# A change to a kernel

A Trainium2 kernel in raw Bass. Each change is traced through the code before it is run; then its result is given, and at the end why.

## The inputs

From the reference program:

~~~python
D_MODEL = 1024
BATCH = 1
SEQ = 512
DEPTH = 1
N_HEADS = 8
N_KV_HEADS = 2
HEAD_DIM = 64
GQA_GROUP = N_HEADS // N_KV_HEADS
ATTN_DIM = N_HEADS * HEAD_DIM
KV_DIM = N_KV_HEADS * HEAD_DIM
WINDOW = 128
ATTN_BLOCK = 128
ROT_DIM = HEAD_DIM // 4
ROPE_THETA = 500000.0
CONV_DIM = D_MODEL // 2
CONV_WIDTH = 3
SPLIT_SIZES = (ATTN_DIM, KV_DIM, KV_DIM, CONV_DIM, CONV_DIM, CONV_DIM, D_MODEL, D_MODEL)
PROJ_WIDTH = sum(SPLIT_SIZES)
SPLIT_POINTS = tuple(int(v) for v in np.cumsum(SPLIT_SIZES)[:-1])
N_GROUPS = 4
EXPERTS_PER_GROUP = 8
N_EXPERTS = N_GROUPS * EXPERTS_PER_GROUP
TOP_K = 2
D_FF_EXPERT = D_MODEL // 4
MOE_BLOCK = 128
NORM_EPS = 1e-6
MASK_VALUE = -1e30
DEPTH_2 = 2
GRID_W = 64
Q_BLOCK = 128
ROPE_THETA_2 = 10000.0
EPS = 1e-6
A_HEADS = 8
A_KV_HEADS = 2
B_HEADS = 8
B_Q_RANK = 384
B_KV_RANK = 256
B_NOPE = 64
B_ROPE = 32
B_V = 64
C_HEADS = 16
C_WIN_ROWS = 8
C_WIN_COLS = 16
D_FF = 4 * D_MODEL
A_Q = A_HEADS * HEAD_DIM
A_KV = A_KV_HEADS * HEAD_DIM
def setup_inputs(seed=0):
    out = dict(first_inputs(seed))
    for name, value in second_inputs(seed + 1).items():
        if name != "x":
            out[name + "_2"] = value
    return out
def setup_inputs(seed=0):
    import zlib
    import numpy as np
    out = dict(_drawn_inputs(seed))
    spreads = {}
    factors = {'q_norm_g': 7.567,
     'k_norm_g': 8.0,
     'attn_sink': 8.0,
     'b_router_group': 7.907,
     'b_router_expert': 5.142,
     'norm_mix_2': 4.155,
     'ev_a_q_norm_2': 8.0,
     'ev_a_k_norm_2': 8.0,
     'ev_b_q_norm_2': 8.0,
     'ev_b_kv_norm_2': 8.0,
     'od_rpb_2': 7.115}
    for name, (base, spread) in spreads.items():
        noise = np.random.default_rng([zlib.crc32(name.encode()), seed]).standard_normal(out[name].shape)
        drawn = base * np.exp(spread * noise) if base else spread * noise
        out[name] = __import__('jax').numpy.asarray(drawn.astype(out[name].dtype))
    for name, factor in factors.items():
        out[name] = (out[name] * factor).astype(out[name].dtype)
    return out
~~~

## The kernel

This version passes the check below. Parts that the changes do not touch are left out, as marked.

~~~python
from contextlib import ExitStack
import numpy as np
import concourse.bass as bass
from concourse import mybir
F = mybir.dt.float32
R = mybir.dt.float32r
I32 = mybir.dt.int32
U32 = mybir.dt.uint32
ALU = mybir.AluOpType
ACT = mybir.ActivationFunctionType
AX = mybir.AxisListType.X
T = 512
# ... lines 13 to 30 left out
def after(e, sem, n):
    if n > 0:
        e.wait_ge(sem, n)
# ... lines 34 to 53 left out
def program(nc, A):
    ctx = ExitStack()
    with ctx:
        def sem(name):
            return ctx.enter_context(nc.semaphore(name))
        def at(name, shape, dt, kb):
            return nc.alloc_sbuf_tensor_at(name, shape, dt, offset=BASE + int(kb * KB))
        banks = ctx.enter_context(nc.psum_tensor("bank", [128, 8, 512], F))
        bank = [banks[:, i, :] for i in range(8)]
# ... lines 63 to 65 left out
        whi = [at(f"whi{i}", [128, 1024], R, k) for i, k in enumerate((104, 112, 116))]
        wlo = [at(f"wlo{i}", [128, 1024], R, k) for i, k in enumerate((108, 120, 124))]
        ident = at("ident", [128, 128], F, 128)
# ... lines 69 to 77 left out
        bro = at("bro", [128, 36], F, 133.25)
        wr = at("wr", [128, 8, 36], F, 133.5)
        nsink = at("nsink", [128, 8], F, 134.625)
        GO = at("GO", [128, 4, 32], F, 134.75)
        fl = at("fl", [128, 1], F, 135.25)
        fli = at("fli", [1, 1], I32, 135.375)
        tok = at("tok", [128, 8, 2], F, 135.5)
        rbc = at("rbc", [128, T], F, 136)
        acc = at("acc", [128, T], F, 138)
        tm = [at(f"tm{i}", [128, T], F, 140 + 2 * i) for i in range(2)]
        rc, fcol, gslot, tslot = keep[:, 0:4], keep[:, 16:20], keep[:, 24:40], keep[:, 40:42]
        consts = ((ident, "c_ident"), (ones, "c_ones"), (bones, "c_bones"), (permB, "c_permB"), (triu, "c_triu"),
                  (io64, "c_io64"), (tok, "c_tok"), (bro, "b_router"), (wr, "w_router"))
        qF = at("qF", [128, 4, T], F, 144)
        kF = at("kF", [128, T], F, 152)
        vF = at("vF", [128, 4, 128], F, 154)
# ... lines 94 to 100 stand in the diff
        PTF = [[at("PTF0", [128, 5, 256], F, 174), at("PTF1", [128, 5, 256], F, 187.5)],
               [at("PTF2", [128, 5, 256], F, 192.5), at("PTF3", [128, 5, 256], F, 197.5)]]
        PbF = [at(f"PbF{i}", [128, 384], F, k) for i, k in enumerate((138, 139.5, 141, 142.5, 156, 157.5))]
        M1 = at("M1", [128, 2, 8, T], R, 144)
        gm = [at(f"gm{i}", [128, T], F, 176 + 2 * i) for i in range(8)]
        XG = at("XG", [128, 8, T], F, 176)
        g2 = vec[:, VEC_G2:VEC_G2 + 8]
        GU = [at(f"GU{i}", [128, 8, 512], F, k) for i, k in enumerate((64, 144, 16, 32, 80, 176, 112))]
        DN = [at(f"DN{i}", [128, 2, 1024], F, k) for i, k in enumerate((48, 56, 96, 104, 192, 168))]
        lgs = at("lgs", [36, T], F, 200)
        rows = [at(f"rows{b}", [128, D], F, 160 + 4 * b) for b in range(4)]
        onehot = at("onehot", [128, 8, CAP], F, 200)
        M = at("M", [128, 8, 3, NE], F, 136)
        hb = [at(f"hb{i}", [128, D], F, k) for i, k in enumerate((140, 164))]
        hT = at("hT", [128, 8, 128], F, 160)
        yb = [at(f"yb{i}", [128, D], F, k) for i, k in enumerate((136, 200))]
        hid = at("hid", [128, 256], F, 133.5)
        hidT = at("hidT", [128, 2, 128], F, 204)
        YG = [[at(f"YG{k}{b}", [128, D], F, n + 4 * b) for b in range(4)] for k, n in enumerate((144, 64))]
        place = at("place", [128, T], F, 205)
        pick = [at(f"pick{q}", [128, T], R, 192 + 2 * q) for q in range(2)]
        yhi, ylo = ([at(f"y{n}{q}", [128, D], R, k) for q, k in enumerate(ks)]
                    for n, ks in (("hi", (168, 164)), ("lo", (172, 160))))
# ... lines 124 to 134 left out
            return t
        L = small("L", 4, 36)
        best = {n: [small(n + c, 4, 1 if c in "mi" else w) for c in ("m", "d", "x", "i", "o")]
                for n, w in (("g", 4), ("u", 8), ("v", 8))}
        gd, gs, pg = small("gd", 4, 4), small("gs", 4, 1), small("pg", 4, 1)
        ei4, ein, e2, osum = small("ei4", 4, 4, 8), small("ein", 4, 8), small("e2", 4, 8), small("osum", 4, 8)
        dd, ex = small("dd", 4, 1), small("ex", 4, 1)
        AK, AS = small("AK", 2, 4, 32), small("AS", 4, 32)
        tmp, rr, ok = small("tmp", 2, 4, 32), small("rr", 2, 4), small("ok", 2, 4)
        dn, gt, gk, gov = small("dn", 4, 1), small("gt", 2, 4), small("gk", 2, 4), small("gov", 2, 4)
        flag = small("flag", 8)
        ropeA = at("ropeA", [128, 2, T], F, 156)
        ropeB = [at("ropeB0", [128, T], F, 160), at("ropeB1", [128, T], F, 204)]
        turnQ = [at(f"turnQ{i}", [128, T], F, 156 + 2 * i) for i in range(2)]
        qA = at("qA", [128, 4, T], F, 144)
        kA = at("kA", [128, T], F, 152)
# ... lines 151 to 157 stand in the diff
        PTA = [[at("PTA0", [128, 4, T], F, 162), at("PTA1", [128, 4, T], F, 170)],
               [at("PTA2", [128, 4, T], F, 26), at("PTA3", [128, 4, T], F, 34)]]
        PbA = [at(f"PbA{i}", [128, T], F, k) for i, k in enumerate((56, 58, 60, 62, 72, 138))]
        qB = [at(f"qB{i}", [128, T], F, k) for i, k in enumerate((16, 18, 20, 22, 24, 42, 44, 46))]
        kB = at("kB", [128, 8, T], F, 162)
        vB = at("vB", [128, 4, T], F, 144)
        PTB = [[at("PTB0", [128, 4, T], F, 26), at("PTB1", [128, 4, T], F, 34)],
               [at("PTB2", [128, 4, T], F, 188), at("PTB3", [128, 4, T], F, 196)]]
        PbB = [at(f"PbB{i}", [128, T], F, k) for i, k in enumerate((178, 180, 182, 184, 186, 204, 152, 154))]
        U = at("U", [128, 2, 8, T], R, 144)
        fu = [at(f"fu{i}", [128, T], F, 176 + 2 * i) for i in range(4)]
        qC = at("qC", [128, 8, T], F, 144)
        kC = at("kC", [128, 8, T], F, 160)
        vC = at("vC", [128, 4, D], F, 176)
        rb8 = at("rb8", [128, T], F, 196)
        bia = [at(f"bia{i}", [128, 896], F, 192 + 3.5 * i) for i in range(2)]
        PTC = [[at("PTC0", [128, 4, T], F, 48), at("PTC1", [128, 4, T], F, 56)],
               [at("PTC2", [128, 4, T], F, 64), at("PTC3", [128, 4, T], F, 72)]]
        PbC = [at(f"PbC{i}", [128, 384], F, k) for i, k in enumerate((199.25, 200.75, 202.25, 203.75, 205.25, 138, 139.5, 141))]
# ... lines 177 to 184 left out
        for n, (name, w) in enumerate(VECS):
# ... lines 186 to 224 left out
        s_hi, s_lo, s_tile, s_free = sem("split_hi"), sem("split_lo"), sem("tile_done"), sem("bank_freed")
        s_hhi, s_hlo, s_wr = sem("scaled_hi"), sem("scaled_lo"), sem("router_scaled")
        s_sq, s_acc, s_ssq, s_rexp, s_rbc = sem("squared"), sem("squares_added"), sem("square_sum"), sem("root_first"), sem("root")
        s_zsq, s_bones, s_hrt, s_hrt2, s_qn = sem("head_squared"), sem("head_sum"), sem("head_root"), sem("head_root2"), sem("head_normed")
        s_perm, s_cos, s_sin, s_rope = sem("turned"), sem("by_cos"), sem("by_sin"), sem("rotated")
        s_part = [sem(f"s_partners{i}") for i in range(2)]
        s_vt, s_vnat = sem("v_turned"), sem("v_natural")
# ... lines 232 to 257 left out
        def product(e, c, n, tiles):
            e.wait_ge(s_lo, c + 1)
            count = len(tiles)
            for k, (hi, lo) in enumerate(tiles):
# ... lines 262 to 284 left out
        def turn_four(e, out, src, idn, w=128):
            for b in range(4):
                last = e.transpose(out[:, b * w:(b + 1) * w], src(b), idn)
            return last
        def head_sum(e, i, g, s):
            e.wait_ge(s_zsq, g + 1)
            after(e, s_qn, g - 1)
            e.matmul(bank[4 + i % 2][:, :], bones[:, :], s[:, :], start=True, stop=True).then_inc(s_bones, 1)
        def heads_tensor(e, h, q, k, v, v_ready, ready, PT, Pb):
# ... lines 294 to 309 left out
            for t in range(h.end):
# ... lines 311 to 321 left out
                if u >= 0:
                    pi, b = h.step(u)
                    lo, hi = h.kbs[b]
                    for hd in range(2):
# ... lines 326 to 329 left out
                        for j in range(hi - lo):
                            last = e.transpose(out[:, j * 128:(j + 1) * 128], pb[:, j * 128:(j + 1) * 128], ident[:, :])
                        last.then_inc(s_tr, 1)
                    if pi:
                        values(pi - 1, (b,))
            yield h.end
            values(h.pairs - 1, range(4))
        def n_tiles(Hn):
            return [(Hn[:, 0, i, :], Hn[:, 1, i, :]) for i in range(8)]
        def tensor_front(e):
            n1 = n_tiles(H[0])
            products(e, (0,), (0,), n1, 0, 4, s_hlo, 0)
            products(e, (1,), (1,), n1, 0, 4, s_hlo, 0)
            products(e, (0, 1), (0, 1), n1, 4, 8, s_hlo, 0)
            product(e, 2, 2, n1)
            e.wait_ge(s_const, 144)
            square_sum(e, 0)
# ... lines 347 to 359 stand in the diff
                    e.wait_ge(s_free, 9)
            for t in heads_tensor(
                    e, hF, lambda pi, hd, b: qF[64 * hd:64 * hd + 64, pi, b * 128:(b + 1) * 128],
                    lambda pi, hd, lo, hi: kF[64 * hd:64 * hd + 64, lo * 128:hi * 128],
                    lambda pi, kb, hd: vF[:, kb, 64 * hd:64 * hd + 64], lambda pi: e.wait_ge(s_vnat, 1), ready, PTF, PbF):
                if t < hF.end:
                    c = 10 + t // 2
                    if t % 2 == 0:
                        e.wait_ge(s_free, c - 2 if c >= 12 else 8)
                    slices(e, c, conv_bank(c), n1, 4 * (t % 2), 4 * (t % 2) + 4)
                else:
                    e.wait_ge(s_mx, 32)
                    product(e, GATE + 1, 0, n1)
            at_tiles = [(attn_hi(k), attn_lo(k)) for k in range(4)]
            cv_tiles = [(conv_hi(k), conv_lo(k)) for k in range(4)]
            for i in range(8):
                for j, tiles in enumerate((n1, n1, cv_tiles, at_tiles)):
# ... lines 377 to 386 left out
                    after(e, s_free, max(c - 7, GATE + 1) if c > GATE + 6 else 0)
# ... lines 388 to 407 left out
            turn_four(e, bank[6], lambda b: lgs[:, b * 128:(b + 1) * 128], ident[0:36, 0:36], 36).then_inc(s_lg, 1)
            e.wait_ge(s_free, OUT1 + 8)
            for n in range(8):
                b, hf = n // 2, n % 2
                after(e, s_rows, n - 3)
                for k in range(4):
                    last = e.transpose(bank[n % 4][:, k * 128:(k + 1) * 128], X[:, 4 * hf + k, b * 128:(b + 1) * 128],
                                       ident[:, :])
# ... lines 416 to 434 left out
        def turn_rows_tensor(e, p):
            e.wait_ge(s_hb[p % 2], 16 * (p // 2 + 1))
            for hf in range(2):
# ... lines 438 to 441 left out
                for k in range(4):
                    i = 4 * hf + k
                    last = e.transpose(bank[hf][:, k * 128:(k + 1) * 128], hb[p % 2][:, i * 128:(i + 1) * 128], ident[:, :])
                last.then_inc(s_ht, 1)
        def tensor_experts(e, p0, p1):
            if p0 == 0:
                turn_rows_tensor(e, 0)
            for p in range(p0, p1):
# ... lines 450 to 453 left out
                after(e, s_hid, p - 1)
# ... lines 455 to 464 left out
                after(e, s_hidT, p)
                e.transpose(bank[4][:, 0:128], hid[:, 0:128], ident[:, :])
                e.transpose(bank[4][:, 128:256], hid[:, 128:256], ident[:, :]).then_inc(s_hidt, 1)
# ... lines 468 to 470 left out
                for h2 in range(2):
                    after(e, s_yv if h2 else s_ya, p)
# ... lines 473 to 477 left out
        def tensor_combine(e):
            for b, hf in ((0, 0), (1, 0), (0, 1), (1, 1), (2, 0), (2, 1), (3, 0), (3, 1)):
# ... lines 480 to 487 left out
                for i in range(4 * hf, 4 * hf + 4):
                    e.matmul(bank[i][:, b * 128:(b + 1) * 128], YG[0][b][:, i * 128:(i + 1) * 128], ident[:, :],
# ... lines 490 to 499 left out
        def tensor_rest(e):
# ... lines 501 to 506 left out
            for n in range(8):
                after(e, r_xg, n - 3)
                for k in range(4):
                    i = 4 * (n % 2) + k
                    last = e.transpose(ups[n % 4][:, k * 128:(k + 1) * 128], orow[n // 2][:, i * 128:(i + 1) * 128], ident[:, :])
                last.then_inc(r_xt, 1)
            e.wait_ge(r_xg, 8)
            for x in range(NE):
                s = x % 2
                e.wait_ge(r_dg, x + 1)
                after(e, r_hid, 2 * x)
                e.matmul(gate[:, :], ones[:, :], odg[:, :], start=True, stop=True).then_inc(r_gate, 1)
                e.wait_ge(r_w[s], 32 * (x // 2 + 1))
                for m in range(2):
                    for j in range(2):
                        after(e, r_took, 4 * (x - 1) + 2 * m + j + 1)
                        for k in range(8):
                            last = e.matmul(ups[2 * m + j][:, :], oGU[s][:, k, (2 * j + m) * 128:(2 * j + m + 1) * 128],
                                            XG[:, k, :], start=k == 0, stop=k == 7)
                        last.then_inc(r_mm, 1)
                e.wait_ge(r_hid, 2 * x + 2)
                for i in range(8):
                    n = (8 * x + i) % 3
                    after(e, r_add, 8 * x + i - 2)
                    for k in range(2):
                        last = e.matmul(outs[n][:, :], oDN[:, k, i * 128:(i + 1) * 128], oa[k][:, :],
                                        start=k == 0, stop=k == 1)
                    last.then_inc(r_down, 1)
            e.wait_ge(r_add, 8 * NE)
        def tensor_back(e):
            n3 = n_tiles(H[0])
            e.wait_ge(s_comb, 3)
            products(e, (58, 59, 60), (0, 1, 2), n3, 0, 8, s_hlo, 8)
            square_sum(e, 2)
            for i in range(5):
# ... lines 542 to 554 stand in the diff
                if pi == hd == b == 0:
                    e.wait_ge(s_rope, 10)
                    e.wait_ge(s_free, 67)
            for t in heads_tensor(
                    e, hA, lambda pi, hd, b: qA[64 * hd:64 * hd + 64, pi, b * 128:(b + 1) * 128],
                    lambda pi, hd, lo, hi: kA[64 * hd:64 * hd + 64, lo * 128:hi * 128],
                    lambda pi, kb, hd: vA[:, kb, 64 * hd:64 * hd + 64], lambda pi: e.wait_ge(s_vnat, 2), ready_a, PTA, PbA):
                if t in (0, 1):
                    if t == 0:
                        e.wait_ge(s_free, 66)
                    slices(e, 68, late_bank(68), n3, 4 * t, 4 * t + 4)
                if t in (2, 3, 4):
                    slices(e, ROT, late_bank(ROT), n3, 3 * t - 6, min(3 * t - 3, 8))
                if t == 4:
                    e.wait_ge(s_free, 69)
                    for a in range(2):
                        e.wait_ge(s_fsum, 2 + a)
# ... lines 572 to 600 left out
            for t in heads_tensor(
# ... lines 602 to 605 left out
                if t == 1:
                    e.wait_ge(s_lo, UV + 1)
                    for b, n in enumerate(UV_BANKS):
# ... lines 609 to 633 left out
            def value_tile(i):
                e.wait_ge(s_free, freed(QKV + 16 + i))
                after(e, s_vnat, i if i >= 2 else 0)
                turn_four(e, bank[4 + i % 2], lambda b: tm[i % 2][:, b * 128:(b + 1) * 128], ident[:, :]).then_inc(s_vt, 1)
# ... lines 638 to 667 left out
            def turn_out(b, hf):
                n = out_bank(b, hf)
                for k in range(4):
                    last = e.transpose(bank[n][:, k * 128:(k + 1) * 128], X[:, 4 * hf + k, b * 128:(b + 1) * 128], ident[:, :])
# ... lines 672 to 724 left out
        def split_hi(e, last):
            while act_split[0] <= min(last, END - 1):
# ... lines 727 to 729 left out
                after(e, s_tile, c - 2)
# ... lines 731 to 733 left out
                act_split[0] += 1
        def scale_hi(e, n, i, Hn, gname):
            e.activation(Hn[:, 0, i, :], X[:, i, :], ACT.Identity, bias=0.0, scale=col(gname, i)).then_inc(s_hhi, 1)
        def square(e, j, i):
            if i == 0:
                after(e, s_ssq, j)
                e.activation(acc[:, :], X[:, 0, :], ACT.Square).then_inc(s_sq, 1)
            else:
                after(e, s_acc, 7 * j + i - 2 if i > 2 else 7 * j)
                e.activation(tm[i % 2][:, :], X[:, i, :], ACT.Square).then_inc(s_sq, 1)
        def root(e, j, n, fine):
            e.wait_ge(s_ssq, j + 1)
            own_act.add(e.activation(rbc[:, :], bank[n][:, :], ACT.Ln, bias=col("eps"), scale=1.0 / D))
            e.wait_ge(own_act.sem, own_act.n)
            e.activation(rbc[:, :], rbc[:, :], ACT.Exp, scale=-0.5).then_inc(s_rexp if fine else s_rbc, 1)
            if fine:
# ... lines 750 to 764 stand in the diff
                src = bank[h.out_banks[pi % len(h.out_banks)]][:, :]
                e.wait_ge(s_pv, h.pair0 + pi + 1)
                e.copy(hi_out(pi), view(src) if view else src).then_inc(s_oh, 1)
            for t in range(h.end):
                if t < h.n:
                    pi, b = h.step(t)
                    lo, hi = h.kbs[b]
                    nk = (hi - lo) * 128
                    s = st[t % 4]
                    for hd in range(2):
                        pb = Pb[(2 * t + hd) % len(Pb)]
                        e.wait_ge(s_mx, h.unit0 + 2 * t + hd + 1)
                        if 2 * t >= len(Pb) and not h.mask:
                            e.wait_ge(s_tr, h.unit0 + 2 * t + hd + 1 - len(Pb))
                        src = pb if h.mask else bank[h.scores(t) + hd]
                        e.activation(pb[:, 0:nk], src[:, 0:nk], ACT.Exp, bias=s[:, hd:hd + 1],
# ... lines 781 to 799 left out
        def scalar_front(e):
# ... lines 801 to 812 left out
            head_square(e, 0, 0, ZF)
            for i in range(5):
                split_hi(e, 5 + i)
                if i < 4:
                    e.wait_ge(s_free, i + 2)
                    head_square(e, i + 1, i + 1, ZF)
                head_root(e, i, i, ZF, False)
# ... lines 820 to 870 left out
        def scalar_experts(e, p0, p1):
# ... lines 872 to 878 left out
            for p in range(p0, p1):
                e.wait_ge(s_up, p + 1)
                after(e, s_hidt, p)
                e.activation(hid[:, :], bank[2 + p % 2][:, 0:256], ACT.Silu).then_inc(s_silu, 1)
                e.wait_ge(s_dnm, 2 * p + 1)
                after(e, s_y[p % 2], 16 * (p // 2))
# ... lines 885 to 907 left out
        def scalar_back(e):
# ... lines 909 to 918 left out
            head_square(e, 0, 5, ZA)
            for i in range(5):
                split_hi(e, 63 + i)
                if i < 4:
                    e.wait_ge(s_free, 58 + i + 2)
                    head_square(e, i + 1, 5 + i + 1, ZA)
                head_root(e, i, 5 + i, ZA, True)
            def factor_in(i):
# ... lines 927 to 934 left out
                e.activation(dst[:, :], src, ACT.Square).then_inc(s_ch, 1)
# ... lines 936 to 939 left out
            for t in heads_scalar(e, hA, PTA, PbA, lambda i: H[1][:, 0, i, :]):
# ... lines 941 to 954 left out
                if t == hA.end:
                    for odd in range(2):
                        p0 = 0 if odd else 64
                        e.wait_ge(s_rope, 11)
# ... lines 959 to 1004 left out
        def ffn_scalar(e, f0, j, Hn, gname):
            root(e, j, 7, False)
            for q in range(4):
                for i in range(8):
# ... lines 1009 to 1014 left out
                    after(e, s_ulo, g - 1)
                    e.activation(b[:, :], a[:, :], ACT.Square).then_inc(s_usq, 1)
# ... lines 1017 to 1042 left out
            e.wait_ge(s_hhi, n + i + 1)
            e.scalar_tensor_tensor(Hn[:, 1, i, :], X[:, i, :], col(gname, i), Hn[:, 0, i, :].bitcast(F),
                                   ALU.mult, ALU.subtract).then_inc(s_hlo, 1)
        def add_square(e, j, i):
            if i:
                e.wait_ge(s_sq, 8 * j + i + 1)
                after(e, s_acc, 7 * j + i - 1)
                e.tensor_tensor(acc[:, :], acc[:, :], tm[i % 2][:, :], ALU.add).then_inc(s_acc, 1)
        def own(e, instruction):
            own_vec.add(instruction)
            e.wait_ge(own_vec.sem, own_vec.n)
        def newton(e, total, n, y2, y, out):
            own(e, e.scalar_tensor_tensor(y2[:, :], total[:, :], n * EPS, y2[:, :], ALU.add, ALU.mult))
            own(e, e.tensor_scalar(y2[:, :], y2[:, :], -0.5 / n, 1.5, ALU.mult, ALU.add))
            return e.tensor_tensor(out[:, :], y[:, :], y2[:, :], ALU.mult)
        def fine_root(e, k, n):
            e.wait_ge(s_rexp, 2 * k)
# ... lines 1060 to 1069 stand in the diff
            else:
                e.wait_ge(s_hrt, g + 1)
            e.scalar_tensor_tensor(m[:, :], z[:, :], col(gname), s[:, :], ALU.mult, ALU.mult).then_inc(s_qn, 1)
        def rotate(e, i, g, sin, z, s, out):
            e.wait_ge(s_part[i % 2], 64 * (i // 2 + 1 + (3 - i % 2 if g >= 5 else 0)))
            e.tensor_tensor(s[:, :], s[:, :], sin, ALU.mult).then_inc(s_sin, 1)
            add_rotated(e, g, z, s, out)
        def add_rotated(e, g, z, s, out):
            e.wait_ge(s_cos, g + 1)
            e.wait_ge(s_sin, g + 1)
            e.tensor_tensor(out, z[:, :], s[:, :], ALU.add).then_inc(s_rope, 1)
        def natural(e, n, g, out, w=128):
            e.wait_ge(s_vt, g + 1)
            e.tensor_copy(out, bank[n][:, 0:4 * w].rearrange("p (a b) -> p a b", b=w)).then_inc(s_vnat, 1)
        def heads_vector(e, h, PT, Pb, mask, mask_ready, lo_out, hi_in, view=None):
            def out(pi):
                src = bank[h.out_banks[pi % len(h.out_banks)]][:, :]
# ... lines 1087 to 1139 left out
        def residual(e, c, n):
            e.wait_ge(s_tile, c + 1)
            after(e, s_free, freed(c) - 1)
            i = n[1]
            e.tensor_tensor(X[:, i, :], X[:, i, :], bank[n[0]][:, :], ALU.add).then_inc(s_free, 1)
        def vector_front(e):
            e.wait_ge(s_vec, 16)
            own(e, e.tensor_scalar(nsink[:, :], vec[:, VEC["sink"]:VEC["sink"] + 8], -1.0, None, ALU.mult))
            own(e, e.tensor_scalar(col("akg"), col("akg"), 0.125, None, ALU.mult))
            for i in range(8):
                scale_lo(e, 0, i, H[0], "g1")
                if i in (0, 3, 6):
                    split_lo(e, i // 3)
            for i in range(8):
                add_square(e, 0, i)
            split_lo(e, 4)
            e.wait_ge(s_rbc, 1)
# ... lines 1157 to 1168 stand in the diff
            def conv_take(c):
                i, j = divmod(c - CONV, 3)
                u, (ta, tb, tc) = upad[i % 2], cf[3 * (i % 2):3 * (i % 2) + 3]
                src = bank[conv_bank(c)][:, :]
                e.wait_ge(s_tile, c + 1)
                if j == 0:
                    after(e, s_clo, i - 1)
                    e.tensor_tensor(ta[:, :], src, rbc[:, :], ALU.mult).then_inc(s_free, 1)
                elif j == 1:
                    e.tensor_tensor(tb[:, :], src, rbc[:, :], ALU.mult).then_inc(s_free, 1)
                    e.wait_ge(s_free, c + 1)
                    e.tensor_tensor(u[:, 1:T + 1], ta[:, :], tb[:, :], ALU.mult).then_inc(s_u, 1)
                else:
                    e.wait_ge(s_cv1, i + 1)
                    e.wait_ge(s_u, i + 1)
                    own(e, e.scalar_tensor_tensor(ta[:, :], u[:, 0:T], col("cv0", i), tc[:, :], ALU.mult, ALU.add))
                    own(e, e.scalar_tensor_tensor(tb[:, :], u[:, 2:T + 2], col("cv2", i), ta[:, :], ALU.mult, ALU.add))
                    e.tensor_tensor(tc[:, :], src, rbc[:, :], ALU.mult).then_inc(s_free, 1)
                    e.wait_ge(s_free, c + 1)
                    e.tensor_tensor(ta[:, :], tc[:, :], tb[:, :], ALU.mult).then_inc(s_cv, 1)
            def conv_rest(i):
                e.wait_ge(s_chi, i + 1)
                e.tensor_tensor(conv_lo(i), cf[3 * (i % 2)][:, :], conv_hi(i).bitcast(F), ALU.subtract).then_inc(s_clo, 1)
# ... lines 1192 to 1198 stand in the diff
                                  lambda pi, hd, b: None, attn_lo, attn_hi):
                if t == 0:
                    conv_rest(0)
                    conv_take(9)
                if t == 1:
                    natural(e, 5, 0, vF[:, :, :])
                if t in (6, 12):
                    conv_rest(t // 6)
                if t % 2 == 0 and 2 <= t <= 16:
                    conv_take(9 + t // 2)
                if t % 2:
                    split_lo(e, 12 + t // 2)
                if t == hF.end:
                    conv_rest(3)
                    split_lo(e, GATE + 3)
            for i in range(8):
# ... lines 1215 to 1221 left out
                after(e, s_mlo, i - 1)
                e.tensor_tensor(ga[:, :], bank[ng[0]][:, :], rbc[:, :], ALU.mult).then_inc(s_free, 1)
                e.wait_ge(s_tile, c + 2)
                e.tensor_tensor(gc[:, :], bank[ng[1]][:, :], rbc[:, :], ALU.mult).then_inc(s_free, 1)
# ... lines 1226 to 1328 left out
        def vector_experts(e, p0, p1):
            if p0 == 0:
                turn_rows_vector(e, 0)
            for p in range(p0, p1):
# ... lines 1333 to 1337 left out
                after(e, s_dnm, 2 * p)
                e.tensor_copy(hidT[:, :, :], bank[4][:, 0:256].rearrange("p (k q) -> p k q", q=128)).then_inc(s_hidT, 1)
                if p < NP - 1:
                    e.wait_ge(s_dnm, 2 * p + 2)
                    after(e, s_y[p % 2], 16 * (p // 2))
# ... lines 1343 to 1368 left out
        def vector_rest(e):
# ... lines 1370 to 1381 left out
            for x in range(NE):
                after(e, r_gate, x)
                for b in range(4):
                    last = e.tensor_scalar(odg[:, b * 128:(b + 1) * 128], ident[:, :], GO[:, b, x:x + 1], None, ALU.mult)
                last.then_inc(r_dg, 1)
                for m in range(2):
# ... lines 1388 to 1390 left out
                    after(e, r_down, 8 * x)
# ... lines 1392 to 1396 left out
                    settle(e.tensor_tensor(b[:, :], b[:, :], bank[0][:, :], ALU.mult))
                    e.wait_ge(r_silu, 2 * x + m + 1)
                    e.tensor_tensor(a[:, :], a[:, :], b[:, :], ALU.mult).then_inc(r_hid, 1)
                for i in range(8):
                    e.wait_ge(r_down, 8 * x + i + 1)
                    after(e, r_add, 8 * x + i)
                    e.tensor_tensor(X[:, i, :], X[:, i, :], bank[5 + (8 * x + i) % 3][:, :], ALU.add).then_inc(r_add, 1)
            e.wait_ge(r_add, 8 * NE)
        def vector_back(e):
            for i in range(6, 8):
                scale_lo(e, 8, i, H[0], "gm0")
            for i in range(8):
                add_square(e, 2, i)
            split_lo(e, 63)
            fine_root(e, 1, 7)
            e.wait_ge(s_rbc, 3)
# ... lines 1413 to 1424 stand in the diff
                e.scalar_tensor_tensor(CH[:, 1, i, :], bank[late_bank(c)][:, :], col("bg", i), CH[:, 0, i, :].bitcast(F),
                                       ALU.mult, ALU.subtract).then_inc(s_free, 1)
                if i not in (0, 3):
                    a = 0 if i < 3 else 1
                    after(e, s_fsum, 1 if i == 2 else 0)
                    e.tensor_tensor(facc[a][:, :], facc[a][:, :], tm[i % 2][:, :], ALU.add).then_inc(s_fsum, 1)
            def factor_root(a, step):
                w = (384, 256)[a]
                if step == 0:
                    e.wait_ge(s_froot, a + 1)
                    own(e, e.tensor_tensor(r2[:, :], fq[a][:, :], fq[a][:, :], ALU.mult))
                elif step == 1:
                    own(e, e.scalar_tensor_tensor(r2[:, :], facc[a][:, :], w * EPS, r2[:, :], ALU.add, ALU.mult))
                elif step == 2:
                    own(e, e.tensor_scalar(r2[:, :], r2[:, :], -0.5 / w, 1.5, ALU.mult, ALU.add))
                elif step == 3:
                    own(e, e.tensor_tensor(fq[a][:, :], fq[a][:, :], r2[:, :], ALU.mult))
                else:
                    e.tensor_tensor(fq[a][:, :], fq[a][:, :], rbc[:, :], ALU.mult).then_inc(s_frdy, 1)
# ... lines 1444 to 1450 stand in the diff
                    split_lo(e, ROT)
                if t == 1:
                    natural(e, 5, 1, vA[:, :, :])
                    factor_take(3)
                if t in (2, 3):
                    split_lo(e, ROT + t - 1)
                if t == 3:
                    factor_take(4)
                if t == 4:
                    own(e, e.tensor_tensor(r2[:, :], rbc[:, :], rbc[:, :], ALU.mult))
                if t == 5:
                    e.wait_ge(s_tile, ROT + 1)
                    e.tensor_tensor(KR[:, :], bank[late_bank(ROT)][:, :], rbc[:, :], ALU.mult).then_inc(s_free, 1)
                    for a in range(2):
                        e.wait_ge(s_fac, a + 1)
                        e.tensor_tensor(facc[a][:, :], bank[2 + a][:, :], r2[:, :], ALU.mult).then_inc(s_fmean, 1)
# ... lines 1467 to 1518 left out
            own(e, e.tensor_scalar(rb8[:, :], rbc[:, :], 0.125, None, ALU.mult))
            def value_take(i):
                e.wait_ge(s_tile, QKV + 16 + i + 1)
                after(e, s_vnat, i + 1 if i >= 2 else 0)
                n = 7 if i == 7 else i % 4
                e.tensor_tensor(blocked(tm[i % 2][:, :]), by_row(bank[n][:, :]), by_row(rbc[:, :]),
# ... lines 1525 to 1527 left out
            for i in range(23):
# ... lines 1529 to 1534 left out
                if i < 16:
                    dst = (qC if i < 8 else kC)[:, i % 8, :]
                    e.wait_ge(s_tile, c + 1)
                    e.tensor_tensor(blocked(dst), by_row(bank[i % 4][:, :]), by_row((rb8 if i < 8 else rbc)[:, :]),
# ... lines 1539 to 1571 left out
        def ffn_vector(e, f0, j, Hn, gname, n):
            e.wait_ge(s_rbc, j + 1)
            for q in range(4):
                for i in range(8):
# ... lines 1576 to 1580 left out
                    after(e, s_usq, g - 1)
                    e.scalar_tensor_tensor(a[:, :], bank[i % 4][:, :], 0.0, rbc[:, :], ALU.max, ALU.mult).then_inc(s_free, 1)
# ... lines 1583 to 1590 left out
                            scale_lo(e, n, i, Hn, gname)
                        if Hn is not None or i < 7:
                            add_square(e, j + 1, i)
        def rotate_cos(e, i, g, cos, m, z):
            e.wait_ge(s_qn if g < 10 else s_free, g + 1 if g < 10 else ROT + 1)
            e.tensor_tensor(z[:, :], m[:, :], cos, ALU.mult).then_inc(s_cos, 1)
        def heads_pool(e, h, Pb):
            for t in range(h.n):
                lo, hi = h.kbs[h.step(t)[1]]
                nk = (hi - lo) * 128
                e.wait_ge(s_rs, h.step0 + t + 1)
                for hd in range(2):
                    pb = Pb[(2 * t + hd) % len(Pb)]
                    e.tensor_scalar(pb[:, 0:nk], pb[:, 0:nk], st[t % 4][:, 4 + hd:5 + hd], 1.0, ALU.mult,
                                    ALU.mult).then_inc(s_nm, 1)
                yield t
        def gpsimd_front(e):
# ... lines 1608 to 1614 stand in the diff
            e.memset(hb[0][:, :], 0.0).then_inc(s_zset, 1)
            e.wait_ge(s_zset, 2)
            e.wait_ge(s_hrow, 64)
            e.wait_ge(s_idx, 2)
            gather(e, 0)
            e.memset(hb[1][:, :], 0.0).then_inc(s_zset, 1)
            e.wait_ge(s_zset, 3)
            gather(e, 1)
        def gather(e, p):
            e.indirect_dma_start(
                out=hb[p % 2][:, :], out_offset=None, in_=A["hrow"],
                in_offset=bass.IndirectOffsetOnAxis(ap=idx[:, 0, p:p + 1], axis=0), bounds_check=T - 1,
                oob_is_err=False).then_inc(s_hb[p % 2], 16)
        def gpsimd_experts(e):
            e.wait_ge(s_zero, 128)
            for p in range(NP):
                if p + 2 < NP:
                    e.wait_ge(s_ht, 2 * p + 2)
                    gather(e, p + 2)
                if p + 2 >= NP:
                    continue
                e.wait_ge(s_ya, p + 1)
                e.wait_ge(s_yv, p + 1)
                e.indirect_dma_start(
                    out=A["ybuf"], out_offset=bass.IndirectOffsetOnAxis(ap=idx[:, 1, p:p + 1], axis=0),
                    in_=yb[p % 2][:, :], in_offset=None, bounds_check=2 * T - 1, oob_is_err=False).then_inc(s_y[p % 2], 16)
            e.wait_ge(s_flag, 1)
        def gpsimd_combine(e):
            low(e, 0, 0)
            low(e, 0, 1)
            for b in range(2):
                e.wait_ge(s_yg[b], 32)
                for hf in range(2):
                    add_both(e, b, hf).then_inc(s_wp, 1)
# ... lines 1649 to 1655 stand in the diff
                    rotate_cos(e, 1, 10, ropeB[0][:, :], KR, tm[0])
            for h, Pb in ((hB, PbB), (hC, PbC)):
                for t in heads_pool(e, h, Pb):
                    pass
        chunks = [(A["w1_in"][i], 8, 128) for i in range(6)]
        chunks += [(A["w1_conv"][i], 8, 128) for i in range(12)]
        for i in range(8):
            chunks += [(A["w1_ga"][i], 8, 128), (A["w1_gc"][i], 8, 128), (A["w1_cp"][i], 4, 128), (A["w1_ap"][i], 4, 128)]
        chunks += [(A["w1_out"][i], 8, 128) for i in range(8)]
        chunks += [(A["w2_in"][i], 8, 128) for i in range(6)] + [(A["w2_c"][i], 8, 128) for i in range(5)]
        chunks += [(A["w2_kr"][0], 8, 128)] + [(A["w2_uq"][i], 3, 128) for i in range(8)]
        chunks += [(A["w2_uk"][i], 2, 128) for i in range(4)] + [(A["w2_uv"], 2, 512)]
        chunks += [(A["w2_evo"][i], 8, 128) for i in range(8)]
        for l in range(2):
            if l:
                chunks += [(A["w2_qkv"][i], 8, 128) for i in range(24)] + [(A["w2_odo"][i], 8, 128) for i in range(8)]
            for q in range(4):
                chunks += [(A[f"w_up{l}"][8 * q + i], 8, 128) for i in range(8)]
                chunks += [(A[f"w_down{l}"][8 * q + i], 8, 128) for i in range(8)]
        xT = A["xT"].rearrange("p (k t) -> p k t", t=T)
        sent = [0]
        def load(e, last):
            while sent[0] <= min(last, END - 1):
                c = sent[0]
                ap, kt, m = chunks[c]
                if c < IN2 or c >= IN2 + 6:
                    after(e, s_lo, c - 5)
                elif c == IN2:
                    e.wait_ge(s_dnm, 2 * NP - 4)
                e.dma_start(raw[c % 6][:, 0:kt * m], ap).then_inc(s_raw[c % 6], 16)
# ... lines 1686 to 1692 stand in the diff
        def load_gu(e, x):
            e.dma_start(GU[x % 7][:, :, :], A["w_gu"][x].rearrange("p (k n) -> p k n", n=512)).then_inc(s_gu[x % 7], 16)
        def load_half(e, x, hf, landed):
            e.dma_start(GU[x % 7][:, 4 * hf:4 * hf + 4, :],
                        A["w_gu"][x].rearrange("p (k n) -> p k n", n=512)[:, 4 * hf:4 * hf + 4, :]).then_inc(landed, 16)
        def load_dn(e, x):
            e.dma_start(DN[x % 6][:, :, :], A["w_dn"][x].rearrange("p (k n) -> p k n", n=1024)).then_inc(s_dn[x % 6], 16)
        def sync_front(e):
            e.dma_start(vec[:], A["vec"]).then_inc(s_vec, 16)
            for i in range(8):
                e.dma_start(X[:, i, :], xT[:, i, :]).then_inc(s_x[i], 16)
                if i % 3 == 0:
                    load(e, i // 3)
            for tile, name in consts:
                src = A[name]
                if name == "w_router":
                    src = src.rearrange("p (k n) -> p k n", n=36)
# ... lines 1710 to 1713 left out
            e.dma_start(ropeF[:, :, :], A["c_ropeF"].rearrange("p (a t) -> p a t", a=2)).then_inc(s_tab, 16)
            e.dma_start(maskF[:, :], A["c_maskF"]).then_inc(s_tab, 16)
            for i in range(5):
                load(e, 9 + i)
                partners(e, i, i, ZF, 8)
# ... lines 1719 to 1777 left out
        def sync_rest(e):
# ... lines 1779 to 1782 left out
            for x in range(NE):
                s = x % 2
                after(e, r_down, 8 * (x - 1))
# ... lines 1786 to 1788 left out
                after(e, r_down, 8 * x)
                e.dma_start(oDN[:, :, :], A["w_dn"][x].rearrange("p (k n) -> p k n", n=1024)).then_inc(r_w[s], 16)
            e.wait_ge(r_add, 8 * NE)
        def sync_back(e):
            e.wait_ge(s_comb, 8)
            e.dma_start(ropeA[:, :, :], A["c_ropeA"].rearrange("p (a t) -> p a t", a=2)).then_inc(s_tab, 16)
            for i in range(5):
                load(e, 67 + i)
                partners(e, i, 5 + i, ZA, 32)
            load(e, LOWC + 10)
            e.wait_ge(s_rope, 10)
# ... lines 1800 to 1857 left out
VECS = [("eps", 1), ("g1", 8), ("g2", 8), ("gm0", 8), ("gf0", 8), ("gm1", 8), ("gf1", 8), ("gfin", 8),
        ("qg", 1), ("kg", 1), ("aqg", 1), ("akg", 1), ("sink", 8), ("cv0", 4), ("cv1", 4),
        ("cv2", 4), ("cvb", 4), ("bg", 5)]
A_HEAD = np.r_[0:16, 32:48, 16:32, 48:64]
def tables():
# ... lines 1863 to 1909 left out
    for i, p in enumerate((64, 0)):
# ... lines 1911 to 1917 left out
def layout(v):
# ... lines 1919 to 1990 left out
    for n, s in (("qg", "q_norm_g"), ("kg", "k_norm_g"), ("aqg", "ev_a_q_norm_2"), ("akg", "ev_a_k_norm_2")):
        g = arr(s)[0]
        if n in ("aqg", "akg"):
# ... lines 1994 to 2022 left out
~~~

## The check

Each version is built for the chip and then run in the instruction-level simulator with its race detector on. The run must end, and the outputs must be finite and agree with the reference within bounds. A version can fail by a data race, a semaphore race, a deadlock, NaN or inf, wrong values, a read of memory that it has not written, or a refusal by the build. The simulator fills memory that was never written with NaN and refuses most reads of bytes that still belong to an earlier tile. The race detector takes semaphore waits and drains, with what follows from them, as order. Queue order serves between TensorE's matmuls and transposes, except in the row-tile case below; on another engine it does not order a compute instruction's write after an earlier compute instruction's read, whatever the distance. It also counts as data races, when nothing orders them, two engines on one PSUM bank and 32-partition quadrant, reads included; two matmuls from different row tiles of one tiling mode into one bank and quadrant; and two Pool instructions in which different Q7 cores both read or both write the same 16 partitions, the cores being counted from each operand's start partition. A wait on an engine's compute instruction covers its earlier compute instructions. Most reads of SBUF or PSUM bytes last written under another tensor's name are refused, padding included.

## Change 1, to the kernel above

~~~diff
--- before.py
+++ after.py
@@ -94,7 +94,8 @@
         ropeF = at("ropeF", [128, 2, T], F, 156)
         maskF = at("maskF", [128, 384], F, 160)
         zero = at("zero", [128, 1024], F, 203)
-        ZF = [[at(f"q{n}{i}", [128, T], F, k + 2 * i) for i in range(2)] for n, k in (("z", 188), ("s", 192), ("n", 196))]
+        ZF = [[at(f"q{n}{i}", [128, T], F, k) for i, k in enumerate(ks)]
+              for n, ks in (("z", (188, 190, 179)), ("s", (192, 194, 181)), ("n", (196, 198)))]
         upad = [at(f"upad{i}", [128, T + 2], F, 183 + 2.25 * i) for i in range(2)]
         cf = [at(f"cf{i}", [128, T], F, 162 + 2 * i) for i in range(6)]
         H1 = H[1][:, :, :, :].rearrange("p a k t -> p (a k) t")
@@ -151,7 +152,8 @@
         vA = at("vA", [128, 4, 128], F, 154)
         CH = at("CH", [128, 2, 5, T], R, 182)
         KR = at("KR", [128, T], F, 202)
-        ZA = [[at(f"w{n}{i}", [128, T], F, k + 2 * i) for i in range(2)] for n, k in (("z", 162), ("s", 166), ("n", 170))]
+        ZA = [[at(f"w{n}{i}", [128, T], F, k) for i, k in enumerate(ks)]
+              for n, ks in (("z", (162, 164, 174)), ("s", (166, 168, 176)), ("n", (170, 172)))]
         facc = [at(f"facc{i}", [128, T], F, 76 + 2 * i) for i in range(2)]
         r2 = at("r2", [128, T], F, 74)
         fq = [at(f"fq{i}", [128, T], F, 178 + 2 * i) for i in range(2)]
@@ -347,13 +349,13 @@
             for i in range(5):
                 after(e, s_free, i)
                 product(e, 3 + i, (3 + i) % 4, n1)
-                head_sum(e, i, i, ZF[1][i % 2])
+                head_sum(e, i, i, ZF[1][i % 3])
             e.wait_ge(s_free, 5)
             product(e, 8, conv_bank(8), n1)
             e.wait_ge(s_free, 7)
             product(e, 9, conv_bank(9), n1)
             e.wait_ge(s_qn, 4)
-            turn_four(e, bank[5], lambda b: ZF[0][1][:, b * 128:(b + 1) * 128], ident[:, :]).then_inc(s_vt, 1)
+            turn_four(e, bank[5], lambda b: ZF[0][2][:, b * 128:(b + 1) * 128], ident[:, :]).then_inc(s_vt, 1)
             def ready(pi, hd, b):
                 if pi == hd == b == 0:
                     e.wait_ge(s_rope, 5)
@@ -542,13 +544,13 @@
                 if i:
                     e.wait_ge(s_free, 58 + i)
                 product(e, 61 + i, (3 + i) % 4, n3)
-                head_sum(e, i, 5 + i, ZA[1][i % 2])
+                head_sum(e, i, 5 + i, ZA[1][i % 3])
             e.wait_ge(s_free, 63)
             product(e, 66, late_bank(66), n3)
             e.wait_ge(s_free, 65)
             product(e, 67, late_bank(67), n3)
             e.wait_ge(s_qn, 9)
-            turn_four(e, bank[5], lambda b: ZA[0][1][:, b * 128:(b + 1) * 128], ident[:, :]).then_inc(s_vt, 1)
+            turn_four(e, bank[5], lambda b: ZA[0][2][:, b * 128:(b + 1) * 128], ident[:, :]).then_inc(s_vt, 1)
             cq = [(CH[:, 0, k, :], CH[:, 1, k, :]) for k in range(3)]
             ckv = [(CH[:, 0, k, :], CH[:, 1, k, :]) for k in range(3, 5)]
             def ready_a(pi, hd, b):
@@ -750,15 +752,16 @@
                 e.wait_ge(s_rexp, 1 if j == 2 else 3)
                 e.activation(acc[:, :], rbc[:, :], ACT.Square).then_inc(s_rexp, 1)
         def head_square(e, i, g, Z):
-            e.activation(Z[1][i % 2][:, :], Z[0][i % 2][:, :], ACT.Square).then_inc(s_zsq, 1)
+            e.activation(Z[1][i % 3][:, :], Z[0][i % 3][:, :], ACT.Square).then_inc(s_zsq, 1)
         def head_root(e, i, g, Z, fine):
-            s = Z[1][i % 2]
+            s = Z[1][i % 3]
             e.wait_ge(s_bones, g + 1)
             own_act.add(e.activation(s[:, :], bank[4 + i % 2][:, :], ACT.Ln, bias=col("eps"), scale=1.0 / 64))
             e.wait_ge(own_act.sem, own_act.n)
             e.activation(s[:, :], s[:, :], ACT.Exp, scale=-0.5).then_inc(s_hrt, 1)
             if fine:
                 e.wait_ge(s_hrt, g + 1)
+                e.wait_ge(s_rope, g - 1)
                 e.activation(Z[2][i % 2][:, :], s[:, :], ACT.Square).then_inc(s_hrt2, 1)
         def heads_scalar(e, h, PT, Pb, hi_out, view=None):
             def out(pi):
@@ -1060,10 +1063,10 @@
             newton(e, bank[n], D, acc, rbc, rbc).then_inc(s_rbc, 1)
         def head_in(e, c, i, g, Z, n):
             e.wait_ge(s_tile, c + 1)
-            after(e, s_rope, g - 1)
-            e.tensor_tensor(Z[0][i % 2][:, :], bank[n][:, :], rbc[:, :], ALU.mult).then_inc(s_free, 1)
+            after(e, s_rope, g - 2)
+            e.tensor_tensor(Z[0][i % 3][:, :], bank[n][:, :], rbc[:, :], ALU.mult).then_inc(s_free, 1)
         def head_scale(e, i, g, Z, gname, fine):
-            z, s, m = (t[i % 2] for t in Z)
+            z, s, m = Z[0][i % 3], Z[1][i % 3], Z[2][i % 2]
             if fine:
                 e.wait_ge(s_hrt2, g - 4)
                 own(e, newton(e, bank[4 + i % 2], 64, m, s, s))
@@ -1157,12 +1160,12 @@
             head_in(e, 0, 0, 0, ZF, 0)
             for i in range(5):
                 split_lo(e, 5 + i)
+                head_in(e, i + 1, i + 1, i + 1, ZF, (i + 1) % 4)
+                head_scale(e, i, i, ZF, "qg" if i < 4 else "kg", False)
                 if i >= 1:
                     if i == 1:
                         e.wait_ge(s_tab, 32)
-                    rotate(e, i - 1, i - 1, ropeF[:, 1, :], ZF[0][(i - 1) % 2], ZF[1][(i - 1) % 2], qF[:, i - 1, :])
-                head_in(e, i + 1, i + 1, i + 1, ZF, (i + 1) % 4)
-                head_scale(e, i, i, ZF, "qg" if i < 4 else "kg", False)
+                    rotate(e, i - 1, i - 1, ropeF[:, 1, :], ZF[0][(i - 1) % 3], ZF[1][(i - 1) % 3], qF[:, i - 1, :])
             for i in range(2):
                 own(e, e.memset(upad[i][:, 0:1], 0.0))
                 own(e, e.memset(upad[i][:, T + 1:T + 2], 0.0))
@@ -1192,7 +1195,7 @@
             conv_take(6)
             conv_take(7)
             split_lo(e, 10)
-            rotate(e, 4, 4, ropeF[:, 1, :], ZF[0][0], ZF[1][0], kF[:, :])
+            rotate(e, 4, 4, ropeF[:, 1, :], ZF[0][1], ZF[1][1], kF[:, :])
             conv_take(8)
             split_lo(e, 11)
             for t in heads_vector(e, hF, PTF, PbF, lambda hd, b: maskF[:, 128 if b == 0 else 0:256 if b == 3 else 384],
@@ -1413,12 +1416,12 @@
             head_in(e, 58, 0, 5, ZA, 0)
             for i in range(5):
                 split_lo(e, 61 + i + 2)
+                head_in(e, 59 + i, i + 1, 6 + i, ZA, (i + 1) % 4)
+                head_scale(e, i, 5 + i, ZA, "aqg" if i < 4 else "akg", True)
                 if i >= 1:
                     if i == 1:
                         e.wait_ge(s_tab, 64)
-                    rotate(e, i - 1, 5 + i - 1, ropeA[:, 1, :], ZA[0][(i - 1) % 2], ZA[1][(i - 1) % 2], qA[:, i - 1, :])
-                head_in(e, 59 + i, i + 1, 6 + i, ZA, (i + 1) % 4)
-                head_scale(e, i, 5 + i, ZA, "aqg" if i < 4 else "akg", True)
+                    rotate(e, i - 1, 5 + i - 1, ropeA[:, 1, :], ZA[0][(i - 1) % 3], ZA[1][(i - 1) % 3], qA[:, i - 1, :])
             def factor_take(i):
                 c = LOWC + i
                 e.wait_ge(s_ch, 2 * i + 2)
@@ -1444,7 +1447,7 @@
             for i in range(3):
                 split_lo(e, LOWC + i + 2)
                 if i == 2:
-                    rotate(e, 4, 9, ropeA[:, 1, :], ZA[0][0], ZA[1][0], kA[:, :])
+                    rotate(e, 4, 9, ropeA[:, 1, :], ZA[0][1], ZA[1][1], kA[:, :])
                 factor_take(i)
             for t in heads_vector(e, hA, PTA, PbA, None, None, lambda i: H[1][:, 1, i, :], lambda i: H[1][:, 0, i, :]):
                 if t == 0:
@@ -1608,7 +1611,7 @@
             e.memset(zero[:, :], 0.0).then_inc(s_zset, 1)
             e.wait_ge(s_tab, 32)
             for i in range(5):
-                rotate_cos(e, i, i, ropeF[:, 0, :], ZF[2][i % 2], ZF[0][i % 2])
+                rotate_cos(e, i, i, ropeF[:, 0, :], ZF[2][i % 2], ZF[0][i % 3])
             for t in heads_pool(e, hF, PbF):
                 pass
             e.wait_ge(s_acc, 14)
@@ -1649,7 +1652,7 @@
         def gpsimd_back(e):
             e.wait_ge(s_tab, 64)
             for i in range(5):
-                rotate_cos(e, i, 5 + i, ropeA[:, 0, :], ZA[2][i % 2], ZA[0][i % 2])
+                rotate_cos(e, i, 5 + i, ropeA[:, 0, :], ZA[2][i % 2], ZA[0][i % 3])
             for t in heads_pool(e, hA, PbA):
                 if t == 5:
                     e.wait_ge(s_tabB, 32)
@@ -1686,7 +1689,7 @@
                 sent[0] += 1
         def partners(e, i, g, Z, n):
             e.wait_ge(s_qn, g + 1)
-            m, s = Z[2][i % 2], Z[1][i % 2]
+            m, s = Z[2][i % 2], Z[1][i % 3]
             for p in (0, 64):
                 e.dma_start(s[p:p + n, :], m[p + n:p + 2 * n, :]).then_inc(s_part[i % 2], 16)
                 e.dma_start(s[p + n:p + 2 * n, :], m[p:p + n, :]).then_inc(s_part[i % 2], 16)
~~~

### Trace

1. The diff in order.
 - ZF gains a third z (179) and a third s (181); n stays at 196 and 198. ZA gains z at 174 and s at 176.
 - Tensor front and back: `head_sum` reads `[1][i % 3]`; the v transposes read `[0][2]`.
 - ScalarE: `head_square` and `head_root` use `i % 3`; the fine branch gains `e.wait_ge(s_rope, g - 1)`.
 - VectorE: `head_in` waits `s_rope` g-2 instead of g-1 and writes `i % 3`; `head_scale` takes z and s by 3, m by 2; both loops run head_in, head_scale, then rotate(i-1); the last rotates use slot 1.
 - GPSIMD and sync: `rotate_cos` writes z by 3 and `partners` writes s by 3.

2. Addresses, front. A [128,512] F tile is 2 KiB per partition. z2 is 179–181 and s2 is 181–183. PTF0 is 5·256·4 = 5 KiB from 174, ending at 179 exactly. upad0 begins at 183. cf ends at 174, and gm and XG come later. The printed front tensors touch neither new range. Some allocations are in left-out lines and cannot be checked.

3. Addresses, back. z2 is 174–176 and s2 is 176–178. fq0 begins at 178, ropeA ends at 160, and CH begins at 182. PTA1 is 170–178 and covers both new tiles. Older names there are ylo0 (172–176) and GU5 (176–192), both read by TensorE. head_in for c=60 waits `s_tile` 61, a later TensorE completion that covers those reads. The square into s2 waits on the head_in's `s_free`. Each tile is wholly written before any read, so no stale name is read.

4. Slot indices. Heads 0..4 and v=5 take slots 0,1,2,0,1,2. Head 4 is slot 1, as both final rotates say, and v is slot 2, as both `turn_four` calls say. m stays by 2, and `rotate_cos` and `partners` agree with that.

5. Can head_in overwrite a live z? In front trip i, head_in writes g=i+1 and waits `s_rope` ≥ i-1. The slot held head i-2, whose rotate makes s_rope i-1. For i=2 it waits 1, and head 0's rotate ran in trip 1. For i=4 it waits 3, meaning head 2 is rotated, and v takes slot 2. That rotate had waited `s_cos`, so the Pool write is also behind it. Closed, and the wait is met by an earlier VectorE instruction, so no stall arises.

6. Can ScalarE overwrite a live s? `head_square(i+1)` waits `s_free` i+2, raised by head_in(i+1), which itself waited for rotate(i-2). That rotate waited `s_part` for the partner DMAs into the same s. The slot's former head is exactly i-2. In the back, `s_free` 58+i+2 belongs to head_in with g=6+i, which waited s_rope 4+i: five front rotates plus i-1 back ones, again rotate(i-2). Closed.

7. m has only two slots, and rotate now follows head_scale. Does head_scale(i) in front write m while head i-2 is still read? Its readers are the Pool cosine product and the partner DMAs. rotate(i-2) ends trip i-1, having waited `s_part` at full count and `s_cos`. For i=2, rotate(0) ran in trip 1 before head_scale(2). Closed by VectorE's own executed waits.

8. In the back ScalarE writes m before VectorE does. The old ordering came through head_in's stronger wait, which is now gone. The new line waits s_rope g-1: for i=2, g=7, it is 6, rotate(0) of the back; for i=4 it is 8, rotate(2). i=0 and i=1 wait 4 and 5, already met. The readers of m[i%2] from head i-2 are covered by that rotate's s_part and s_cos waits. Closed.

9. Does that new wait form a cycle? ScalarE in head_root(i) waits for rotate(i-2), the end of vector trip i-1. That needs head_scale(i-1), hence head_root(i-1), already issued, and head_in(i), which needs a tile. VectorE head_scale(i) then waits `s_hrt2` i+1. No arrow returns to head_root(i) from rotate(i-2).

10. Does the reorder stall anything else? Front trip i: head_in(i+1) needs s_tile i+2. For i=0 and i=1 those are products 1 and 2; from i=2 it is the product of tensor trip i-2. head_scale(i) needs s_bones i+1, from head_sum(i), behind product 3+i (needs s_lo 4+i and s_free i) and s_qn i-1. VectorE has already done split_lo(5+i), head_in(i+1) and head_scale(i-2). head_root(i) sits after head_square(i+1), whose s_free i+2 is also done. rotate(i-1) needs s_qn i for both Pool and sync; sync's load(8+i) before partners(i-1) needs s_lo at most 3+i. The back repeats this with constants shifted.

11. Semaphore races on `s_part`, since rotate moved later: rotate(i-1) waits on parity (i-1)%2. partners(i) uses the other semaphore. partners(i+1), of the same parity, needs s_qn from head_scale(i+1), which VectorE issues after rotate(i-1)'s wait. For i=1, rotate(0) waits 64 and partners(2) cannot begin until trip 2. In the back, i=0 waits 64·4, after three front heads on parity 0. Closed. s_cos may already be one ahead, but Pool alone raises it in these loops, and the wait is a lower bound.

12. Pool's cosine for head i can now run before rotate(i-1). It writes z slot i%3 while rotate reads slot (i-1)%3. With s_qn i+1 waited, head_scale's read of z is over, and the square's read lies behind s_hrt. Distinct tiles, closed.

13. v and its transpose. Front: TensorE waits s_free 7, while v's head_in raises 6, and s_qn 4 clears bank 5 of head 3. Back: s_free 65 and s_qn 9 do the same. Front v at 179 meets no PTF. Back v lies in PTA1, filled only after TensorE transposes issued after `turn_four` and behind s_rope 10. Head 4's tiles (190, 194 in front; 164, 168 in back) meet PTF/PTA behind s_rope 5 and 10.

14. PSUM banks and s_free numbering are untouched, since rotate raises no s_free. head_sum's reuse of banks 4 and 5 keeps its s_qn g-1 guard.

15. The riskiest new access is ScalarE's square into m in the back; `e.wait_ge(s_rope, g - 1)` orders it. Left-out allocations over 179–183 remain the small doubt. The forecast is a pass.

Verdict before the run: it passes the check (chance of passing: 91 in 100).

### Result

The version passed the check. It also gave the right result on a Trainium2 chip.

## Why change 1 passed

A near version failed with a data race:

~~~text
RaceCondition: Single-core race (core 0)
WRITE(wn0_235) without proper synchronization with prior op READ(wn0_235) which is Pool instruction #84, but this WRITE is only synchronized with Pool instructions through #83.
Prior Instruction I-19475 :  PL TensorTensor wait:S[head_normed]>=8 out=[dt.float32@wz2_231_set:[[512, 128], [1, 512]]] in=[dt.float32@wn0_235_set:[[512, 128], [1, 512]], dt.float32@ropeA_219_set:[[1024, 128], [1, 512]]] op=AluOpType.mult  update:S[by_cos]++1
[cut]
~~~

From that version to this one:

~~~diff
--- before.py
+++ after.py
@@ -762,4 +762,5 @@
             if fine:
                 e.wait_ge(s_hrt, g + 1)
+                e.wait_ge(s_rope, g - 1)
                 e.activation(Z[2][i % 2][:, :], s[:, :], ACT.Square).then_inc(s_hrt2, 1)
         def heads_scalar(e, h, PT, Pb, hi_out, view=None):
~~~

The weak place is the fine branch in the back. `Z[2]` still has two tiles, and ScalarE's `e.activation(Z[2][i % 2][:, :], s[:, :], ACT.Square)` overwrites one that Pool's `rotate_cos` read two heads earlier. `head_in` now waits only `s_rope` g-2.

In the near version heads 2 and 3 were still covered: before their `head_root`, ScalarE had run `head_square` of the next head, behind its `head_in`, so behind `s_rope` 6 and 7. `if i < 4` gives head 4 no such step. Its last cover is `s_free` 63, from the `head_in` with g=9, which waits `s_rope` 7 and so reaches Pool's product for g=6.

The message fits. The unguarded reader waits `S[head_normed]>=8`, hence g=7, and reads `wn0` into `wz2`. The write is synchronized only through Pool #83, and the reader is #84. The message does not print the writer; by the code it is likely head 4's square.

`e.wait_ge(s_rope, g - 1)` waits 8 there. That count is reached by the rotate of g=7, which had itself waited `s_cos` 8 and the partner DMAs. The deciding rule is the check's: another engine's write needs semaphore order after the read. It adds no cycle, since that rotate ends trip 3, before the `head_scale` needing this square.

The trace in hindsight. Step 8 decided it: it named ScalarE's early write into m, the lost ordering from `head_in`, and the wait of 8 for i=4. It did not single out head 4 as the only back head left open without the new line.

Step 3 is false in "Older names there are ylo0 (172–176) and GU5 (176–192)": M1 (144–176), rows3 (172–176), DN5 (168–176), PTF0 (174–179), gm0 (176–178) and XG (176–192) also cover parts of 174–178.

Step 2 left 179–183 open because some allocations are left out. The pass shows no race or stale read there in the simulated program. The chip gave the right result too.

To carry over. When a buffer ring grows and its wait is loosened, recheck every other ring that relied on that wait, such as the two m tiles here. Include the last trip, where a guard like `if i < 4` drops the step that carried the order.
